# A change to a kernel

A Trainium2 kernel in Tile for eight cores. Each change is traced through the code before it is run; then its result is given, and at the end why.

## The inputs

From the reference program:

~~~python
D_MODEL = 2048
BATCH = 1
SEQ = 256
DEPTH = 1
GLA_HEADS = 4
GLA_DK = D_MODEL // 2 // GLA_HEADS
GLA_DV = D_MODEL // GLA_HEADS
GLA_QK_W = GLA_HEADS * GLA_DK
GLA_V_W = GLA_HEADS * GLA_DV
GLA_LOWRANK = 16
GLA_GATE_NORM = 16.0
GLA_CHUNK = 64
DIL_PATTERNS = ((128, 1), (512, 4), (2048, 16))
DIL_SLOTS = 8
DIL_HEAD_DIM = 128
DIL_W = DIL_SLOTS * DIL_HEAD_DIM
DIL_STEPS = 128
DIL_BLOCK = 128
N_DIL_HEADS = len(DIL_PATTERNS) * DIL_SLOTS
REL_BUCKETS = 32
REL_MAX_DIST = 2048
D_FF = -(-8 * D_MODEL // (3 * 256)) * 256
RMS_EPS = 1e-6
NEG_INF = -1e30
D_IN = 2 * GLA_QK_W + 2 * GLA_V_W + GLA_LOWRANK + 3 * len(DIL_PATTERNS) * DIL_W + 2 * D_MODEL
kernel_name = "hybrid_gla_dilated_gated_merge"
_first_inputs = setup_float32
_narrow_inputs = setup_float32
~~~

The reference program's inputs, by name, type and shape, before any split over the cores:

~~~text
x: bfloat16 [1, 256, 2048]
attn_norm: bfloat16 [1, 2048]
w_in: bfloat16 [1, 2048, 19472]
w_gk_up: bfloat16 [1, 16, 1024]
b_gk: bfloat16 [1, 1024]
gla_norm: bfloat16 [1, 512]
b_gate: bfloat16 [1, 4096]
w_branch_gla: bfloat16 [1, 2048, 2048]
w_branch_dil: bfloat16 [1, 1024, 2048]
w_out: bfloat16 [1, 2048, 2048]
ffn_norm: bfloat16 [1, 2048]
w_ffn_in: bfloat16 [1, 2048, 11264]
w_ffn_out: bfloat16 [1, 5632, 2048]
rel_bias: bfloat16 [32, 24]
final_norm: bfloat16 [2048]
~~~

## The kernel

This version passes the check below.

~~~python
import math
import ml_dtypes
import numpy as np
import concourse.bass as bass
from concourse import mybir
BF = mybir.dt.bfloat16
F32 = mybir.dt.float32
U8 = mybir.dt.uint8
ACTF = mybir.ActivationFunctionType
ALU = mybir.AluOpType
AX = mybir.AxisListType
PE = mybir.EngineType.PE
ENG = {PE, mybir.EngineType.DVE, mybir.EngineType.Activation, mybir.EngineType.Pool}
ALL = ("core_a", "core_b", "hbm")
HEAD = ("core_a", "core_b")
D = 2048
NK = D // 128
FF = 5632
FC = FF // 8
EPS = 1e-6
NEG = -1e30
OFF_K, OFF_V, OFF_G, OFF_LR, OFF_DIL = 1024, 2048, 4096, 6144, 6160
OFF_GA = OFF_DIL + 9 * 1024
OFF_GB = OFF_GA + 2048
DILS = (1, 4, 16)
def input_shard_spec():
    return {
        "w_gk_up": (None, None, HEAD),
        "b_gk": (None, HEAD),
        "gla_norm": (None, "hbm"),
        "w_branch_gla": (None, None, ALL),
        "w_branch_dil": (None, None, ALL),
        "w_out": (None, None, ALL),
        "ffn_norm": (None, ALL),
        "w_ffn_out": (None, None, ALL),
        "final_norm": (ALL,),
    }
def _bucket(dist):
    max_exact = 16
    d = np.maximum(dist, 1).astype(np.float64)
    large = max_exact + (np.log(d / max_exact) / math.log(2048 / max_exact) * 16).astype(np.int64)
    large = np.minimum(large, 31)
    return np.where(dist < max_exact, dist, large).astype(np.int32)
def _onehot():
    t = np.zeros((33, 3, 512), np.float32)
    y = np.arange(512)
    dist = 256 - y
    for g, dil in enumerate(DILS):
        ok = (dist >= 0) & (dist % dil == 0) & (dist <= 128 * dil)
        b = _bucket(np.clip(dist, 0, None))
        for i in range(512):
            t[b[i] if ok[i] else 32, g, i] = 1.0
    return t.reshape(33, 1536).astype(ml_dtypes.bfloat16)
def kernel(tc, ins, outs):
    nc = tc.nc
    out = outs[0]
    V, S, G, T, SY = nc.vector, nc.scalar, nc.gpsimd, nc.tensor, nc.sync
    pid = nc.partition_id()
    hd = pid // 2
    w_in = ins["w_in"][0].rearrange("(k p) c -> p k c", p=128)
    w_fi = ins["w_ffn_in"][0].rearrange("(k p) (t c) -> p k t c", p=128, t=2)
    x_in = ins["x"][0].rearrange("(t p) c -> p t c", p=128)
    c_onehot = nc.inline_tensor(_onehot(), name="c_onehot")
    ident_np = np.eye(128, dtype=np.float32)
    c_idb = nc.inline_tensor(ident_np.astype(ml_dtypes.bfloat16), name="c_idb")
    c_flip = nc.inline_tensor(np.ascontiguousarray(ident_np[::-1]).astype(ml_dtypes.bfloat16), name="c_flip")
    jj, ii = np.meshgrid(np.arange(128), np.arange(128), indexing="ij")
    am = ((jj <= ii) & (jj // 64 == ii // 64)).astype(np.uint8)
    c_am = nc.inline_tensor(np.concatenate([am, am], 1), name="c_am")
    bt_dram = nc.dram_tensor("bt_dram", [1, 1536], BF)
    from contextlib import ExitStack
    sync_dep = mybir.DependencyInfo(mybir.DependencyClass.Sync, mybir.DependencyReason.SCHED_ONLY)
    wq = []
    def wload(out_ap, in_ap, depth=4):
        ins_ = SY.dma_start(out=out_ap, in_=in_ap)
        wq.append(ins_.ins)
        while hold:
            tc.add_manual_dep(ins_.ins, hold.pop().name, sync_dep, reason="held until the exchange is out")
        if depth and len(wq) > depth:
            tc.add_manual_dep(ins_.ins, wq[-1 - depth].name, sync_dep, reason="bounded prefetch")
    hold = []
    def gate_after(i):
        hold.append(i.ins)
    fl = lambda ap: ap.rearrange("p a b -> p (a b)")
    GRP = [list(range(8))]
    HS = [slice(0, 128), slice(128, 256)]
    CH = [(0, 2), (2, 4), (4, 6)]
    es = ExitStack()
    with es:
        P = es.enter_context(tc.sbuf_pool(name="persist", bufs=1))
        WR = es.enter_context(tc.sbuf_pool(name="wreg", bufs=1))
        PS = es.enter_context(tc.psum_pool(name="ps", bufs=1))
        def psum(shape, dt=F32, tag="mm"):
            return PS.tile(shape, dt, name=tag, tag=tag, bufs={"mm": 3, "att": 3, "sc": 1}[tag])
        wQ = WR.tile([128, NK, 256], BF, name="wQ", offset=0)
        wD = WR.tile([128, NK, 1152], BF, name="wD", offset=8192)
        xr = WR.tile([128, 2, D], BF, name="xr", offset=45056)
        wV = WR.tile([128, NK, 256], BF, name="wV", offset=53248)
        wGo = WR.tile([128, NK, 256], BF, name="wGo", offset=61440)
        wF = WR.tile([128, NK, 2 * FC], BF, name="wF", offset=0)
        wX = WR.tile([128, 8, 6, 256], BF, name="wX", offset=45056)
        wG = P.tile([128, NK, 512], BF, name="wG")
        wBd = P.tile([128, 8, 256], BF, name="wBd")
        wBg = P.tile([128, NK, 256], BF, name="wBg")
        wO = P.tile([128, NK, 256], BF, name="wO")
        idb = P.tile([128, 128], BF, name="idb")
        idf = P.tile([128, 128], F32, name="idf")
        vecT = P.tile([128, 32], F32, name="vecT")
        halfb = P.tile([128, 4], F32, name="halfb")
        hgla = P.tile([128, 2], F32, name="hgla")
        hffn = P.tile([128, 2], F32, name="hffn")
        mhalf = P.tile([128, 2], F32, name="mhalf")
        ones_bf = P.tile([128, 1], BF, name="ones_bf")
        gfin = P.tile([128, 256], BF, name="gfin")
        xT = P.tile([128, 2, 256], F32, name="xT")
        xTg = P.tile([128, 2, 256], F32, name="xTg")
        tgate = P.tile([128, 4, 256], BF, name="tgate")
        t1 = P.tile([128, 2, 256], F32, name="t1")
        x1b = P.tile([128, 2, 256], BF, name="x1b")
        stats_all = P.tile([128, 8, 2], F32, name="stats_all")
        lr_all = P.tile([128, 256], BF, name="lr_all")
        qk_all = P.tile([128, 8, 2, 256], BF, name="qk_all")
        rx = P.tile([128, 9, 256], BF, name="rx")
        od_all = P.tile([128, 8, 256], BF, name="od_all")
        og_all = [P.tile([128, 8, 2, 128], BF, name=f"og_all{h}") for h in range(2)]
        cc1 = tc.collective(
            replica_groups=GRP,
            sems=7,
            shared_outs=[stats_all[:], lr_all[:], qk_all[:], rx[:, 0:8, :], od_all[:]] + [t[:] for t in og_all],
        )
        def sender(cc):
            sems = list(cc.sems)
            def send(dst, src, pat, how="repeat"):
                sm = sems.pop(0)
                cc.remote_dma_broadcast_einops(dst, src, remote_sem=sm, **{how: pat})
                cc.wait_inc(sm, 16, acquire=[dst])
            return send
        with tc.sbuf_pool(name="temps", bufs=1) as A, cc1 as cc, tc.manual_schedule(engines={PE}):
            send = sender(cc)
            hT = A.tile([128, NK, 256], BF, name="hT")
            f2k = lambda name, shape: A.tile(shape, F32, name=name, tag="f2k", bufs=5)
            def x_load(q):
                SY.dma_start(out=xr[:, :, q * 512 : q * 512 + 512], in_=x_in[:, :, q * 512 : q * 512 + 512])
            def col_load(dst, base, n, step, depth=4):
                for k0 in range(0, NK, step):
                    ks = slice(k0, k0 + step)
                    wload(dst[:, ks, :], w_in[:, ks, bass.ds(base, n)], depth)
            S.dma_start(out=idb[:], in_=c_idb[:, :])
            vecA = A.tile([16, 128], BF, name="vecA")
            S.dma_start(out=vecA[:], in_=ins["attn_norm"][0].rearrange("(r c) -> r c", c=128))
            x_load(0)
            x_load(1)
            wload(wQ[:, 0:8, :], w_in[:, 0:8, bass.ds(pid * 256, 256)])
            x_load(2)
            x_load(3)
            wload(wQ[:, 8:16, :], w_in[:, 8:16, bass.ds(pid * 256, 256)])
            wlr = A.tile([128, 2, 16], BF, name="wlr")
            SY.dma_start(out=wlr[:], in_=w_in[:, bass.ds(pid * 2, 2), OFF_LR : OFF_LR + 16])
            for c0, n, step in ((0, 256, 8), (256, 256, 8), (512, 256, 8), (768, 384, 4)):
                col_load(wD[:, :, c0 : c0 + n], pid * 1152 + OFF_DIL + c0, n, step)
            col_load(wV, pid * 256 + OFF_V, 256, 8)
            xo = A.tile([128, 2, 256], BF, name="xo")
            SY.dma_start(out=xo[:], in_=x_in[:, :, bass.ds(pid * 256, 256)])
            col_load(wGo, pid * 256 + OFF_G, 256, 8)
            for j, base in enumerate((OFF_GA, OFF_GB)):
                col_load(wG[:, :, j * 256 : j * 256 + 256], pid * 256 + base, 256, 8)
            V.memset(mhalf[:], -0.5)
            V.memset(ones_bf[:], 1.0)
            warm = A.tile([128, 128], BF, name="warm")
            V.memset(warm[:], 0.5)
            scm = f2k("scm", [128, 8, 64])
            G.memset(scm[:], 1.0)
            G.memset(scm[:, :, 0:1], 0.0)
            pw = psum([128, 128], tag="sc")
            for i in range(36):
                T.matmul(pw[:], lhsT=warm[:], rhs=warm[:], start=True, stop=True)
            pv = psum([128, 16], BF, tag="sc")
            T.transpose(pv[:], vecA[:], idb[0:16, 0:16])
            V.tensor_copy(vecT[:, 0:16], pv[:])
            def x_transpose(q4):
                pt = psum([128, 4, 256], BF, tag="mm")
                kt = q4 * 4
                for j in range(4):
                    for t in range(2):
                        T.transpose(pt[:, j, t * 128 : t * 128 + 128], xr[:, t, (kt + j) * 128 : (kt + j) * 128 + 128], idb[:])
                V.tensor_tensor(hT[:, kt : kt + 2, :], pt[:, 0:2, :], vecT[:, kt : kt + 2].unsqueeze(2).to_broadcast([128, 2, 256]), ALU.mult)
                for j in (2, 3):
                    S.activation(hT[:, kt + j, :], pt[:, j, :], ACTF.Copy, scale=vecT[:, kt + j : kt + j + 1])
            def proj(ps_ap, wt, ks=range(NK)):
                for kt in ks:
                    T.matmul(ps_ap, lhsT=wt(kt), rhs=hT[:, kt, :], start=kt == 0, stop=kt == NK - 1)
            def proj_tok(ps_ap, t, wt):
                for kt in range(NK):
                    T.matmul(ps_ap, lhsT=hT[:, kt, t * 128 : t * 128 + 128], rhs=wt(kt), start=kt == 0, stop=kt == NK - 1)
            pq = [psum([128, 256], tag="att") for _ in range(2)]
            x_transpose(0)
            x_transpose(1)
            def qk(ks):
                for d in range(2):
                    proj(pq[d][:], lambda kt: wQ[:, kt, d * 128 : d * 128 + 128], ks)
            qk(range(0, 4))
            x_transpose(2)
            qk(range(4, 8))
            x_transpose(3)
            V.tensor_copy(idf[:], idb[:])
            ss = A.tile([128, 2], F32, name="ss")
            junk = A.tile([128, 8, 256], BF, name="junk", tag="u4")
            junk2 = A.tile([128, 8, 256], BF, name="junk2", tag="z4")
            S.activation(fl(junk[:]), xr[:, 0, :], ACTF.Square, accum_out=ss[:, 0:1])
            V.scalar_tensor_tensor(fl(junk2[:]), xr[:, 1, :], 1.0, xr[:, 1, :], ALU.mult, ALU.mult, accum_out=ss[:, 1:2])
            hown = A.tile([128, 2, 256], BF, name="hown")
            V.tensor_copy(hown[:], hT[:, bass.ds(pid * 2, 2), :])
            ms = A.tile([128, 2], F32, name="ms")
            V.tensor_scalar(ms[:], ss[:], 1.0 / D, EPS, ALU.mult, ALU.add)
            rs = A.tile([128, 2], F32, name="rs")
            G.tensor_tensor(rs[:], ms[:], mhalf[:], ALU.pow)
            qk(range(8, 16))
            qk_sb = A.tile([128, 2, 256], BF, name="qk_sb")
            S.copy(qk_sb[:, 0, :], pq[0][:])
            V.tensor_copy(qk_sb[:, 1, :], pq[1][:])
            send(qk_all[:], qk_sb[:], "R p v f -> S p R v f")
            plr = psum([16, 256], tag="att")
            for j in range(2):
                T.matmul(plr[:], lhsT=wlr[:, j, :], rhs=hown[:, j, :], start=j == 0, stop=j == 1)
            lr = A.tile([16, 256], BF, name="lr")
            V.tensor_copy(lr[:], plr[:])
            send(lr_all[:], lr[:], "R p f -> S (R p) f")
            wgk = A.tile([128, 256], BF, name="wgk")
            for r in range(8):
                G.dma_start(out=wgk[r * 16 : r * 16 + 16, :], in_=ins["w_gk_up"][0])
            vecs = A.tile([10, 128], BF, name="vecs")
            G.dma_start(out=vecs[8:10, :], in_=ins["b_gk"][0].rearrange("(r c) -> r c", c=128))
            G.dma_start(out=vecs[0:2, :], in_=ins["gla_norm"][0].rearrange("(r c) -> r c", c=128))
            G.dma_start(out=vecs[2:4, :], in_=ins["ffn_norm"][0].rearrange("(r c) -> r c", c=128))
            bgv = ins["b_gate"][0].rearrange("(t r c) -> t r c", t=2, c=128)
            G.dma_start(out=vecs[4:6, :], in_=bgv[0, bass.ds(pid * 2, 2), :])
            G.dma_start(out=vecs[6:8, :], in_=bgv[1, bass.ds(pid * 2, 2), :])
            rbt = A.tile([33, 3], BF, name="rbt")
            G.memset(rbt[:], NEG)
            rbv = ins["rel_bias"].rearrange("b (g s) -> b g s", s=8)
            G.dma_start(out=rbt[0:32, :].unsqueeze(2), in_=rbv[:, :, bass.ds(pid, 1)])
            onehot = A.tile([33, 1536], BF, name="onehot")
            G.dma_start(out=onehot[:], in_=c_onehot[:, :])
            flip = A.tile([128, 128], BF, name="flip")
            G.dma_start(out=flip[:], in_=c_flip[:, :])
            amask = A.tile([128, 2, 128], U8, name="amask")
            G.dma_start(out=fl(amask[:]), in_=c_am[:, :])
            prx = psum([128, 2, 128], tag="sc")
            for t in range(2):
                T.matmul(prx[:, t, :], lhsT=rs[:, t : t + 1].to_broadcast([128, 128]), rhs=idf[:], start=True, stop=True)
            rbx = A.tile([128, 1, 256], F32, name="rbx")
            V.tensor_copy(rbx[:, 0, :], fl(prx[:]))
            rbx2 = rbx[:].to_broadcast([128, 2, 256])
            us = A.tile([128, 8, 256], BF, name="us", tag="u4")
            def unit_out(i, pd):
                dst = rx[:, 8, :] if i == 8 else us[:, bass.ds((pid + i) % 8, 1), :].rearrange("p a b -> p (a b)")
                V.tensor_tensor(dst, pd[:], rbx[:, 0, :], ALU.mult)
            def unit(i):
                pd = psum([128, 256])
                proj(pd[:], lambda kt: wD[:, kt, i * 128 : i * 128 + 128])
                unit_out(i, pd)
            pd2 = [psum([128, 256]) for _ in range(2)]
            for ks in (range(0, 8), range(8, 16)):
                for i in range(2):
                    proj(pd2[i][:], lambda kt: wD[:, kt, i * 128 : i * 128 + 128], ks)
            for i in range(2):
                unit_out(i, pd2[i])
            pv2 = psum([128, 10], BF, tag="sc")
            T.transpose(pv2[:], vecs[:], idb[0:10, 0:10])
            V.tensor_copy(vecT[:, 16:26], pv2[:])
            V.tensor_scalar(halfb[:], vecT[:, 20:24], 0.5, None, ALU.mult)
            V.tensor_scalar(hgla[:], vecT[:, 16:18], 0.5, None, ALU.mult)
            V.tensor_scalar(hffn[:], vecT[:, 18:20], 0.5, None, ALU.mult)
            unit(2)
            pg = psum([128, 2, 256], tag="att")
            for d in range(2):
                T.matmul(pg[:, d, :], lhsT=wgk[:, d * 128 : d * 128 + 128], rhs=lr_all[:], start=True, stop=True)
            gl = f2k("gl", [128, 2, 256])
            V.tensor_tensor(gl[:], pg[:], rbx2, ALU.mult)
            t_abs = f2k("t_abs", [128, 512])
            for d in range(2):
                S.activation(t_abs[:, d * 256 : d * 256 + 256], gl[:, d, :], ACTF.Abs, bias=vecT[:, 24 + d : 25 + d])
            S.activation(t_abs[:], t_abs[:], ACTF.Exp, scale=-1.0)
            S.activation(t_abs[:], t_abs[:], ACTF.Ln, bias=1.0)
            for d in range(2):
                V.tensor_scalar(gl[:, d, :], gl[:, d, :], vecT[:, 24 + d : 25 + d], 0.0, ALU.add, ALU.min)
            V.tensor_tensor(t_abs[:], fl(gl[:]), t_abs[:], ALU.subtract)
            unit(3)
            bcum = f2k("bcum", [128, 512])
            V.tensor_tensor_scan(bcum[:], fl(scm[:]), t_abs[:], 0.0, ALU.mult, ALU.add)
            eb = f2k("eb", [128, 2, 256])
            S.activation(fl(eb[:]), bcum[:], ACTF.Exp, scale=1.0 / 16)
            enb = f2k("enb", [128, 2, 256])
            S.activation(fl(enb[:]), bcum[:], ACTF.Exp, scale=-1.0 / 16)
            unit(4)
            brow = A.tile([1, 3, 512], BF, name="brow")
            for g in range(3):
                pr = psum([1, 512], tag="att")
                T.matmul(pr[:], lhsT=rbt[:, g : g + 1], rhs=onehot[:, g * 512 : g * 512 + 512], start=True, stop=True)
                S.copy(brow[:, g, :], pr[:])
            G.dma_start(out=bt_dram[:, :], in_=fl(brow[:]))
            BT = A.tile([128, 3, 256], BF, name="BT")
            G.dma_start(out=BT[:], in_=bass.AP(bt_dram, 1, [[1, 128], [512, 3], [1, 256]]))
            ebr = f2k("ebr", [128, 2, 256])
            V.scalar_tensor_tensor(ebr[:], eb[:], 1.0 / 16, rbx2, ALU.mult, ALU.mult)
            G.tensor_tensor(enb[:], enb[:], rbx2, ALU.mult)
            qe = A.tile([128, 2, 256], BF, name="qe")
            V.tensor_tensor(qe[:], qk_all[:, bass.ds(hd, 1), :, :].rearrange("p a b c -> p (a b) c"), ebr[:], ALU.mult)
            unit(5)
            ke = A.tile([128, 2, 256], BF, name="ke")
            V.tensor_tensor(ke[:], qk_all[:, bass.ds(hd + 4, 1), :, :].rearrange("p a b c -> p (a b) c"), enb[:], ALU.mult)
            kte = A.tile([128, 8, 64], BF, name="kte")
            ebc = eb[:].rearrange("p d (c i) -> p (d c) i", i=64)
            V.tensor_tensor(kte[:], ke[:].rearrange("p d (c i) -> p (d c) i", i=64), ebc[:, :, 63:64].to_broadcast([128, 8, 64]), ALU.mult)
            unit(6)
            unit(7)
            send(rx[:, 0:8, :], us[:], "R p S f -> S p R f", "rearrange")
            unit(8)
            for hk in range(2):
                ks = slice(hk * 8, hk * 8 + 8)
                wload(wBg[:, ks], ins["w_branch_gla"][0].rearrange("(k p) c -> p k c", p=128)[:, ks])
            wload(wBd[:], ins["w_branch_dil"][0].rearrange("(k p) c -> p k c", p=128))
            for hk in range(2):
                ks = slice(hk * 8, hk * 8 + 8)
                wload(wO[:, ks], ins["w_out"][0].rearrange("(k p) c -> p k c", p=128)[:, ks])
            for k4 in range(0, NK, 4):
                ks = slice(k4, k4 + 4)
                wload(wF[:, ks, 0:256], w_fi[:, ks, 0, bass.ds(pid * FC + 64, 256)])
                wload(wF[:, ks, 704:1024], w_fi[:, ks, 1, bass.ds(pid * FC, 320)])
            pvv = psum([128, 2, 256])
            v_sb = A.tile([128, 2, 256], BF, name="v_sb")
            for t in range(2):
                proj_tok(pvv[:, t, :], t, lambda kt: wV[:, kt, :])
            for t in range(2):
                S.activation(v_sb[:, t, :], pvv[:, t, :], ACTF.Copy, scale=rs[:, t : t + 1])
            zz = A.tile([128, 9, 256], BF, name="zz", tag="z4")
            sc = 128.0**-0.5
            for b in (0, 1, 3, 4, 6, 7, 2, 5, 8):
                idx = (b + 9 - (pid < b) * 1 + (pid == b - 1) * (9 - b)) % 9 if b else 0
                src = rx[:, 0, :] if b == 0 else rx[:, bass.ds(idx, 1), :].rearrange("p a b -> p (a b)")
                if b % 3 == 0:
                    V.tensor_scalar(zz[:, b, :], src, sc, None, ALU.mult)
                else:
                    V.tensor_copy(zz[:, b, :], src)
            p_n = [None, None]
            def scores(qi):
                nj = 128 * (qi + 1)
                psc = psum([128, 4, 256], tag="sc")
                for g in range(3):
                    T.matmul(psc[:, g, 0:nj], lhsT=flip[:], rhs=BT[:, g, 256 - nj : 256], start=True, stop=False)
                    T.matmul(psc[:, g, 0:nj], lhsT=zz[:, 3 * g, qi * 128 : qi * 128 + 128], rhs=zz[:, 3 * g + 1, 0:nj], start=False, stop=True)
                mx = A.tile([128, 1], F32, name=f"mx{qi}")
                V.tensor_reduce(mx[:], psc[:, 0:3, 0:nj], AX.XY, ALU.max, negate=True)
                pe_ = A.tile([128, 3, nj], BF, name=f"p{qi}")
                ls = A.tile([128, 1], F32, name=f"ls{qi}")
                S.activation(pe_[:], psc[:, 0:3, 0:nj], ACTF.Exp, bias=mx[:], accum_out=ls[:])
                rl = A.tile([128, 1], F32, name=f"rl{qi}")
                V.reciprocal(rl[:], ls[:])
                V.tensor_scalar(fl(pe_[:]), fl(pe_[:]), rl[:], None, ALU.mult)
                p_n[qi] = pe_
            ktT = A.tile([128, 2, 256], BF, name="ktT")
            pkt = psum([128, 2, 256], BF, tag="att")
            ktef = kte[:].rearrange("p (d c) i -> p d (c i)", d=2)
            for t in range(2):
                for d in range(2):
                    T.transpose(pkt[:, t, d * 128 : d * 128 + 128], ktef[:, d, t * 128 : t * 128 + 128], idb[:])
            S.copy(fl(ktT[:]), fl(pkt[:]))
            att = A.tile([128, 2, 128], BF, name="att")
            G.memset(att[:], 0.0)
            pa = psum([128, 2, 128], tag="att")
            for t in range(2):
                for d in range(2):
                    T.matmul(pa[:, t, :], lhsT=ke[:, d, t * 128 : t * 128 + 128], rhs=qe[:, d, t * 128 : t * 128 + 128], start=d == 0, stop=d == 1)
            V.copy_predicated(att[:], amask[:], pa[:])
            scores(1)
            St = A.tile([128, 3, 2, 256], BF, name="St")
            def state(c):
                t, r0 = c // 2, (c % 2) * 64
                pst = psum([128, 2, 256], tag="att")
                for d in range(2):
                    T.matmul(
                        pst[:, d, :],
                        lhsT=ktT[r0 : r0 + 64, t, d * 128 : d * 128 + 128],
                        rhs=v_sb[r0 : r0 + 64, t, :],
                        start=True,
                        stop=True,
                    )
                if c == 0:
                    V.tensor_copy(fl(St[:, 0]), fl(pst[:]))
                else:
                    for d in range(2):
                        V.scalar_tensor_tensor(St[:, c, d], St[:, c - 1, d], ebc[:, d * 4 + c, 63:64], pst[:, d], ALU.mult, ALU.add)
            pgo = psum([128, 2, 256])
            proj(pgo[:, 0, :], lambda kt: wGo[:, kt, 0:128])
            scores(0)
            for c in range(3):
                state(c)
            pvt = psum([128, 2, 3, 128], BF, tag="att")
            for g in range(3):
                for t in range(2):
                    T.transpose(pvt[:, t, g, :], zz[:, 3 * g + 2, t * 128 : t * 128 + 128], idb[:])
            vd = A.tile([128, 2, 3, 128], BF, name="vd")
            S.copy(vd[:].rearrange("p a b c -> p (a b c)"), pvt[:].rearrange("p a b c -> p (a b c)"))
            proj(pgo[:, 1, :], lambda kt: wGo[:, kt, 128:256])
            ug = f2k("ug", [128, 2, 256])
            V.tensor_tensor(ug[:], pgo[:], rbx2, ALU.mult)
            tg = A.tile([128, 2, 256], BF, name="tg")
            S.activation(fl(tg[:]), fl(ug[:]), ACTF.Tanh, scale=0.5)
            sg = ug
            V.scalar_tensor_tensor(fl(sg[:]), fl(tg[:]), 1.0, fl(ug[:]), ALU.add, ALU.mult)
            ppt = psum([128, 9, 128], BF, tag="sc")
            pT = A.tile([128, 9, 128], BF, name="pT")
            for g in range(3):
                for jt in range(2):
                    T.transpose(ppt[:, 3 + g * 2 + jt, :], p_n[1][:, g, jt * 128 : jt * 128 + 128], idb[:])
            V.tensor_copy(fl(pT[:, 3:9, :]), fl(ppt[:, 3:9, :]))
            for g in range(3):
                T.transpose(ppt[:, g, :], p_n[0][:, g, :], idb[:])
            V.tensor_copy(pT[:, 0:3, :], ppt[:, 0:3, :])
            po = [psum([128, 2, 128], tag="att") for _ in range(2)]
            for t in range(2):
                for vt in range(2):
                    c0 = 2 * t
                    T.matmul(po[t][:, vt, :], lhsT=v_sb[:, t, vt * 128 : vt * 128 + 128], rhs=att[:, t, :], start=True, stop=False)
                    for c in (c0, c0 + 1):
                        if c == 0:
                            continue
                        for d in range(2):
                            T.matmul(
                                po[t][:, vt, (c % 2) * 64 : (c % 2) * 64 + 64],
                                lhsT=St[:, c - 1, d, vt * 128 : vt * 128 + 128],
                                rhs=qe[:, d, c * 64 : c * 64 + 64],
                                start=False,
                                stop=c == c0 + 1 and d == 1,
                            )
            sqo = A.tile([128, 2, 2, 128], BF, name="sqo")
            og1 = f2k("og1", [128, 2, 256])
            for t in range(2):
                S.activation(fl(sqo[:, t]), fl(po[t][:]), ACTF.Square)
                for vt in range(2):
                    V.scalar_tensor_tensor(
                        og1[:, vt, t * 128 : t * 128 + 128], po[t][:, vt, :], hgla[:, vt : vt + 1], sg[:, vt, t * 128 : t * 128 + 128], ALU.mult, ALU.mult
                    )
            pod = psum([128, 256], tag="att")
            for g in range(3):
                for jt in range(2):
                    T.matmul(pod[:, 128:256], lhsT=vd[:, jt, g, :], rhs=pT[:, 3 + g * 2 + jt, :], start=g == 0 and jt == 0, stop=g == 2 and jt == 1)
            for g in range(3):
                T.matmul(pod[:, 0:128], lhsT=vd[:, 0, g, :], rhs=pT[:, g, :], start=g == 0, stop=g == 2)
            od = A.tile([128, 256], BF, name="od")
            V.tensor_copy(od[:], pod[:])
            pss = psum([128, 2], tag="att")
            for t in range(2):
                for vt in range(2):
                    T.matmul(pss[:, t : t + 1], lhsT=sqo[:, t, vt, :], rhs=ones_bf[:], start=vt == 0, stop=vt == 1)
            st = A.tile([128, 2], F32, name="st")
            V.tensor_copy(st[:], pss[:])
            send(stats_all[:], st[:], "R p f -> S p R f")
            send(od_all[:], od[:], "R p f -> S p R f")
            def gate(j):
                pga = psum([128, 2, 256])
                for ct in range(2):
                    proj(pga[:, ct, :], lambda kt: wG[:, kt, j * 256 + ct * 128 : 128 + j * 256 + ct * 128])
                uga = f2k("uga", [128, 2, 256])
                V.tensor_tensor(uga[:], pga[:], rbx2, ALU.mult)
                for ct in range(2):
                    S.activation(tgate[:, 2 * j + ct, :], uga[:, ct, :], ACTF.Tanh, scale=0.5, bias=halfb[:, 2 * j + ct : 2 * j + ct + 1])
            gate(1)
            px = psum([128, 2, 256], BF, tag="att")
            for ct in range(2):
                for t in range(2):
                    T.transpose(px[:, ct, t * 128 : t * 128 + 128], xo[:, t, ct * 128 : ct * 128 + 128], idb[:])
            S.copy(fl(xT[:]), fl(px[:]))
            st2 = A.tile([128, 2, 1], F32, name="st2")
            hp = stats_all[:, bass.ds(hd * 2, 2), :].rearrange("p r t -> p t r")
            V.tensor_reduce(st2[:], hp, AX.X, ALU.add)
            st3 = A.tile([128, 2], F32, name="st3")
            V.tensor_scalar(st3[:], st2[:, :, 0], 1.0 / 512, EPS, ALU.mult, ALU.add)
            rg = A.tile([128, 2], F32, name="rg")
            G.tensor_tensor(rg[:], st3[:], mhalf[:], ALU.pow)
            prb = psum([128, 2, 128], tag="att")
            for t in range(2):
                T.matmul(prb[:, t, :], lhsT=rg[:, t : t + 1].to_broadcast([128, 128]), rhs=idf[:], start=True, stop=True)
            for t in range(2):
                og = A.tile([128, 2, 128], BF, name=f"og{t}")
                V.tensor_tensor(og[:], og1[:, :, HS[t]], prb[:, t : t + 1, :].to_broadcast([128, 2, 128]), ALU.mult)
                send(og_all[t][:], og[:], "R p v f -> S p R v f")
            for ct in range(2):
                V.tensor_scalar(xTg[:, ct, :], xT[:, ct, :], vecT[:, 18 + ct : 19 + ct], None, ALU.mult)
            gate(0)
        with tc.sbuf_pool(name="ffn", bufs=1, reuse_waits="tile") as Fp:
            m_all = [Fp.tile([128, 8, 2, 128], BF, name=f"m_all{h}") for h in range(2)]
            x1_all = [Fp.tile([128, 8, 2, 128], BF, name=f"x1_all{h}") for h in range(2)]
            sq_all = [Fp.tile([128, 8], F32, name=f"sq_all{h}") for h in range(2)]
            h_all = [[Fp.tile([128, 8, b - a, 128], BF, name=f"h_all{h}{a}") for a, b in CH] for h in range(2)]
            x2_all = [Fp.tile([128, 8], F32, name=f"x2s{h}") for h in range(2)]
            y_all = [Fp.tile([128, 8, 256], BF, name=f"y_all{h}") for h in range(2)]
            cc2 = tc.collective(
                replica_groups=GRP,
                sems=17,
                shared_outs=[t[:] for t in m_all + x1_all + sq_all] + [t[:] for hh in h_all for t in hh] + [t[:] for t in x2_all] + [t[:] for t in y_all],
                stream="ffn",
            )
            with cc2 as cc, tc.manual_schedule(engines=ENG):
                send = sender(cc)
                branch_gla_done = []
                def branch_dil(h):
                    pb = psum([128, 2, 128], tag="att")
                    for ct in range(2):
                        for k in range(8):
                            T.matmul(pb[:, ct, :], lhsT=wBd[:, k, ct * 128 : ct * 128 + 128], rhs=od_all[:, k, HS[h]], start=k == 0, stop=k == 7)
                    V.scalar_tensor_tensor(t1[:, :, HS[h]], tgate[:, 2:4, HS[h]], 1.0, pb[:], ALU.add, ALU.mult)
                def branch_gla(h):
                    pb = psum([128, 2, 128])
                    for ct in range(2):
                        for k in range(16):
                            T.matmul(pb[:, ct, :], lhsT=wBg[:, k, ct * 128 : ct * 128 + 128], rhs=og_all[h][:, k // 2, k % 2, :], start=k == 0, stop=k == 15)
                    t2 = Fp.tile([128, 2, 128], F32, name=f"t2{h}")
                    V.scalar_tensor_tensor(t2[:], tgate[:, 0:2, HS[h]], 1.0, pb[:], ALU.add, ALU.mult)
                    mm = Fp.tile([128, 2, 128], BF, name=f"mm{h}")
                    branch_gla_done.append(V.tensor_tensor(mm[:], t1[:, :, HS[h]], t2[:], ALU.add))
                    send(m_all[h][:], mm[:], "R p v f -> S p R v f")
                branch_dil(0)
                branch_gla(0)
                gate_after(branch_gla_done[0])
                for k4 in range(0, NK, 4):
                    ks = slice(k4, k4 + 4)
                    wload(wF[:, ks, 256:640], w_fi[:, ks, 0, bass.ds(pid * FC + 320, 384)])
                    wload(wF[:, ks, 1024:1408], w_fi[:, ks, 1, bass.ds(pid * FC + 320, 384)])
                wload(wF[:, :, 640:704], w_fi[:, :, 0, bass.ds(pid * FC, 64)])
                branch_dil(1)
                branch_gla(1)
                x1qs = []
                for h in range(2):
                    pb = psum([128, 2, 128])
                    for ct in range(2):
                        for k in range(16):
                            T.matmul(pb[:, ct, :], lhsT=wO[:, k, ct * 128 : ct * 128 + 128], rhs=m_all[h][:, k // 2, k % 2, :], start=k == 0, stop=k == 15)
                    xg = Fp.tile([128, 2, 128], BF, name=f"xg{h}")
                    for ct in range(2):
                        V.scalar_tensor_tensor(xg[:, ct, :], pb[:, ct, :], hffn[:, ct : ct + 1], xTg[:, ct, HS[h]], ALU.mult, ALU.add)
                    send(x1_all[h][:], xg[:], "R p v f -> S p R v f")
                    x1f = Fp.tile([128, 2, 128], F32, name=f"x1f{h}")
                    x1s = V.scalar_tensor_tensor(x1f[:], pb[:], 0.5, xT[:, :, HS[h]], ALU.mult, ALU.add)
                    x1q = Fp.tile([128, 2, 128], BF, name=f"x1q{h}")
                    S.activation(fl(x1q[:]), fl(x1f[:]), ACTF.Square)
                    S.copy(x1b[:, :, HS[h]], x1f[:])
                    x1qs.append(x1q)
                    if h == 1:
                        gate_after(x1s)
                        wfo = ins["w_ffn_out"][0]
                        for r in range(8):
                            wload(
                                wX[:, r, 0:5, :],
                                wfo[r * FC + 64 : r * FC + 704, :].rearrange("(j p) c -> p j c", p=128),
                            )
                        wload(wX[0:64, :, 5, :], wfo.rearrange("(r q) c -> q r c", q=FC)[0:64])
                        SY.dma_start(out=gfin[:], in_=ins["final_norm"][:].partition_broadcast(128))
                for h in range(2):
                    pq1 = psum([128, 1], tag="att")
                    for ct in range(2):
                        T.matmul(pq1[:], lhsT=x1qs[h][:, ct, :], rhs=ones_bf[:], start=ct == 0, stop=ct == 1)
                    q1 = Fp.tile([128, 1], F32, name=f"q1{h}")
                    S.copy(q1[:], pq1[:])
                    send(sq_all[h][:].unsqueeze(2), q1[:], "R p f -> S p R f")
                def ffn_in(h, ci, rb):
                    a, b = CH[ci]
                    hf = Fp.tile([128, b - a, 128], BF, name=f"hf{h}{a}")
                    if b == 6:
                        V.memset(hf[64:128, 1, :], 0.0)
                    for j in range(a, b):
                        pgu = psum([128, 2, 128])
                        if j < 5:
                            for q in range(2):
                                for k in range(NK):
                                    T.matmul(
                                        pgu[:, q, :],
                                        lhsT=wF[:, k, q * 768 + j * 128 : q * 768 + j * 128 + 128],
                                        rhs=x1_all[h][:, k // 2, k % 2, :],
                                        start=k == 0,
                                        stop=k == NK - 1,
                                    )
                            n = 128
                        else:
                            for k in range(NK):
                                T.matmul(pgu[:, 0, :], lhsT=wF[:, k, 640:768], rhs=x1_all[h][:, k // 2, k % 2, :], start=k == 0, stop=k == NK - 1)
                            n = 64
                        if rb is None:
                            r2 = Fp.tile([128, 1], F32, name=f"r2{h}")
                            V.tensor_reduce(r2[:], sq_all[h][:], AX.X, ALU.add)
                            V.tensor_scalar(r2[:], r2[:], 1.0 / D, EPS, ALU.mult, ALU.add)
                            r3 = Fp.tile([128, 1], F32, name=f"r3{h}")
                            G.tensor_tensor(r3[:], r2[:], mhalf[:, 0:1], ALU.pow)
                            prs = psum([128, 128], tag="att")
                            T.matmul(prs[:], lhsT=r3[:].to_broadcast([128, 128]), rhs=idf[:], start=True, stop=True)
                            rb = Fp.tile([128, 1, 128], F32, name=f"rb{h}")
                            S.copy(rb[:, 0, :], prs[:])
                        u = Fp.tile([128, 2, 128], F32, name="u", bufs=2)
                        th = Fp.tile([128, 128], F32, name="th", bufs=2)
                        if n == 128:
                            V.tensor_tensor(u[:], pgu[:], rb[:].to_broadcast([128, 2, 128]), ALU.mult)
                        else:
                            V.tensor_tensor(u[0:n, 0, :], pgu[0:n, 0, :], rb[0:n, 0, :], ALU.mult)
                            V.tensor_tensor(u[0:n, 1, :], pgu[n:128, 0, :], rb[n:128, 0, :], ALU.mult)
                        S.activation(th[0:n], u[0:n, 0, :], ACTF.Tanh, scale=0.5)
                        V.scalar_tensor_tensor(th[0:n], th[0:n], 1.0, u[0:n, 0, :], ALU.add, ALU.mult)
                        V.scalar_tensor_tensor(hf[0:n, j - a, :], th[0:n], 0.5, u[0:n, 1, :], ALU.mult, ALU.mult)
                    send(h_all[h][ci][:], hf[:], "R p v f -> S p R v f")
                    return rb
                rb = [None, None]
                for ci in range(3):
                    for h in range(2):
                        rb[h] = ffn_in(h, ci, rb[h])
                def ffn_out(pf_ap, h, c0, n, tag):
                    for ct in range(c0 // 128, (c0 + n) // 128):
                        T.matmul(pf_ap[:, ct * 128 - c0 : ct * 128 - c0 + 128], lhsT=x1b[:, ct, HS[h]], rhs=idb[:], start=ct == c0 // 128, stop=False, skip_group_check=True)
                    for ci, (a, b) in enumerate(CH):
                        for j in range(a, b):
                            m = 128 if j < 5 else 64
                            for r in range(8):
                                T.matmul(pf_ap, lhsT=h_all[h][ci][0:m, r, j - a, :], rhs=wX[0:m, r, j, c0 : c0 + n], start=False, stop=j == 5 and r == 7, skip_group_check=True)
                def tail_send(h, q, c0, n, pf, s2, last):
                    jk = Fp.tile([128, n], BF, name=f"jk{h}{q}")
                    S.activation(jk[:], pf[:], ACTF.Square, accum_out=s2[:, q : q + 1])
                    xw = Fp.tile([128, n], BF, name=f"xw{h}{q}")
                    if last:
                        if q:
                            V.tensor_tensor(s2[:, 0:1], s2[:, 0:1], s2[:, 1:2], ALU.add)
                        send(x2_all[h][:].unsqueeze(2), s2[:, 0:1], "R p f -> S p R f")
                    V.tensor_tensor(xw[:], pf[:], gfin[:, c0 : c0 + n], ALU.mult)
                    send(y_all[h][:, :, c0 : c0 + n], xw[:], "R p f -> S p R f")
                def finish(h):
                    r2 = Fp.tile([128, 1], F32, name=f"e2{h}")
                    V.tensor_reduce(r2[:], x2_all[h][:], AX.X, ALU.add)
                    V.tensor_scalar(r2[:], r2[:], 1.0 / D, EPS, ALU.mult, ALU.add)
                    r3 = Fp.tile([128, 1], F32, name=f"e3{h}")
                    G.tensor_tensor(r3[:], r2[:], mhalf[:, 0:1], ALU.pow)
                    for q in range(2):
                        y = fl(y_all[h][:, 4 * q : 4 * q + 4, :])
                        V.tensor_scalar(y, y, r3[:], None, ALU.mult)
                        SY.dma_start(out=out[0, HS[h], q * 1024 : q * 1024 + 1024], in_=y)
                s20 = Fp.tile([128, 1], F32, name="s20")
                s21 = Fp.tile([128, 2], F32, name="s21")
                pf0 = psum([128, 256])
                ffn_out(pf0[:], 0, 0, 256, 0)
                tail_send(0, 0, 0, 256, pf0, s20, True)
                pf1 = psum([128, 128])
                ffn_out(pf1[:], 1, 0, 128, 0)
                tail_send(1, 0, 0, 128, pf1, s21, False)
                finish(0)
                pf2 = psum([128, 128])
                ffn_out(pf2[:], 1, 128, 128, 1)
                tail_send(1, 1, 128, 128, pf2, s21, True)
                finish(1)
~~~

## The check

Each version is built for the chip and then run in the instruction-level simulator with its race detector on. The run must end, and the outputs must be finite and agree with the reference within bounds. A version can fail by a data race, a semaphore race, a deadlock, NaN or inf, wrong values, a read of memory that it has not written, or a refusal by the build. The simulator fills memory that was never written with NaN and refuses most reads of bytes that still belong to an earlier tile. Tile gives a tile its slot at its first write; tiles of one tag take their slots in the order in which the code first writes them, while other ready work may be reordered; a deadlock over slots is found when the kernel is built.

## Change 1, to the kernel above

~~~diff
--- before.py
+++ after.py
@@ -71,7 +71,7 @@
     from contextlib import ExitStack
     sync_dep = mybir.DependencyInfo(mybir.DependencyClass.Sync, mybir.DependencyReason.SCHED_ONLY)
     wq = []
-    def wload(out_ap, in_ap, depth=4):
+    def wload(out_ap, in_ap, depth=3):
         ins_ = SY.dma_start(out=out_ap, in_=in_ap)
         wq.append(ins_.ins)
         while hold:
@@ -135,16 +135,17 @@
                 cc.remote_dma_broadcast_einops(dst, src, remote_sem=sm, **{how: pat})
                 cc.wait_inc(sm, 16, acquire=[dst])
             return send
-        with tc.sbuf_pool(name="temps", bufs=1) as A, cc1 as cc, tc.manual_schedule(engines={PE}):
+        with tc.sbuf_pool(name="temps", bufs=1) as A, cc1 as cc, tc.manual_schedule(engines=ENG):
             send = sender(cc)
             hT = A.tile([128, NK, 256], BF, name="hT")
             f2k = lambda name, shape: A.tile(shape, F32, name=name, tag="f2k", bufs=5)
             def x_load(q):
                 SY.dma_start(out=xr[:, :, q * 512 : q * 512 + 512], in_=x_in[:, :, q * 512 : q * 512 + 512])
-            def col_load(dst, base, n, step, depth=4):
+            def col_load(dst, base, n, step, depth=3):
                 for k0 in range(0, NK, step):
                     ks = slice(k0, k0 + step)
                     wload(dst[:, ks, :], w_in[:, ks, bass.ds(base, n)], depth)
+                    between()
             S.dma_start(out=idb[:], in_=c_idb[:, :])
             vecA = A.tile([16, 128], BF, name="vecA")
             S.dma_start(out=vecA[:], in_=ins["attn_norm"][0].rearrange("(r c) -> r c", c=128))
@@ -156,6 +157,12 @@
             wload(wQ[:, 8:16, :], w_in[:, 8:16, bass.ds(pid * 256, 256)])
             wlr = A.tile([128, 2, 16], BF, name="wlr")
             SY.dma_start(out=wlr[:], in_=w_in[:, bass.ds(pid * 2, 2), OFF_LR : OFF_LR + 16])
+            wgk = A.tile([128, 256], BF, name="wgk")
+            tiny = list(range(8))
+            def between():
+                for r in tiny[:2]:
+                    SY.dma_start(out=wgk[r * 16 : r * 16 + 16, :], in_=ins["w_gk_up"][0])
+                del tiny[:2]
             for c0, n, step in ((0, 256, 8), (256, 256, 8), (512, 256, 8), (768, 384, 4)):
                 col_load(wD[:, :, c0 : c0 + n], pid * 1152 + OFF_DIL + c0, n, step)
             col_load(wV, pid * 256 + OFF_V, 256, 8)
@@ -164,6 +171,19 @@
             col_load(wGo, pid * 256 + OFF_G, 256, 8)
             for j, base in enumerate((OFF_GA, OFF_GB)):
                 col_load(wG[:, :, j * 256 : j * 256 + 256], pid * 256 + base, 256, 8)
+            rbt = A.tile([33, 3], BF, name="rbt")
+            G.memset(rbt[:], NEG)
+            rbv = ins["rel_bias"].rearrange("b (g s) -> b g s", s=8)
+            G.dma_start(out=rbt[0:32, :].unsqueeze(2), in_=rbv[:, :, bass.ds(pid, 1)])
+            onehot = A.tile([33, 1536], BF, name="onehot")
+            G.dma_start(out=onehot[:], in_=c_onehot[:, :])
+            vecs = A.tile([10, 128], BF, name="vecs")
+            G.dma_start(out=vecs[8:10, :], in_=ins["b_gk"][0].rearrange("(r c) -> r c", c=128))
+            G.dma_start(out=vecs[0:2, :], in_=ins["gla_norm"][0].rearrange("(r c) -> r c", c=128))
+            G.dma_start(out=vecs[2:4, :], in_=ins["ffn_norm"][0].rearrange("(r c) -> r c", c=128))
+            bgv = ins["b_gate"][0].rearrange("(t r c) -> t r c", t=2, c=128)
+            G.dma_start(out=vecs[4:6, :], in_=bgv[0, bass.ds(pid * 2, 2), :])
+            G.dma_start(out=vecs[6:8, :], in_=bgv[1, bass.ds(pid * 2, 2), :])
             V.memset(mhalf[:], -0.5)
             V.memset(ones_bf[:], 1.0)
             warm = A.tile([128, 128], BF, name="warm")
@@ -187,8 +207,11 @@
                 for j in (2, 3):
                     S.activation(hT[:, kt + j, :], pt[:, j, :], ACTF.Copy, scale=vecT[:, kt + j : kt + j + 1])
             def proj(ps_ap, wt, ks=range(NK)):
+                first = None
                 for kt in ks:
-                    T.matmul(ps_ap, lhsT=wt(kt), rhs=hT[:, kt, :], start=kt == 0, stop=kt == NK - 1)
+                    mi = T.matmul(ps_ap, lhsT=wt(kt), rhs=hT[:, kt, :], start=kt == 0, stop=kt == NK - 1)
+                    first = first or mi
+                return first
             def proj_tok(ps_ap, t, wt):
                 for kt in range(NK):
                     T.matmul(ps_ap, lhsT=hT[:, kt, t * 128 : t * 128 + 128], rhs=wt(kt), start=kt == 0, stop=kt == NK - 1)
@@ -225,32 +248,10 @@
             lr = A.tile([16, 256], BF, name="lr")
             V.tensor_copy(lr[:], plr[:])
             send(lr_all[:], lr[:], "R p f -> S (R p) f")
-            wgk = A.tile([128, 256], BF, name="wgk")
-            for r in range(8):
-                G.dma_start(out=wgk[r * 16 : r * 16 + 16, :], in_=ins["w_gk_up"][0])
-            vecs = A.tile([10, 128], BF, name="vecs")
-            G.dma_start(out=vecs[8:10, :], in_=ins["b_gk"][0].rearrange("(r c) -> r c", c=128))
-            G.dma_start(out=vecs[0:2, :], in_=ins["gla_norm"][0].rearrange("(r c) -> r c", c=128))
-            G.dma_start(out=vecs[2:4, :], in_=ins["ffn_norm"][0].rearrange("(r c) -> r c", c=128))
-            bgv = ins["b_gate"][0].rearrange("(t r c) -> t r c", t=2, c=128)
-            G.dma_start(out=vecs[4:6, :], in_=bgv[0, bass.ds(pid * 2, 2), :])
-            G.dma_start(out=vecs[6:8, :], in_=bgv[1, bass.ds(pid * 2, 2), :])
-            rbt = A.tile([33, 3], BF, name="rbt")
-            G.memset(rbt[:], NEG)
-            rbv = ins["rel_bias"].rearrange("b (g s) -> b g s", s=8)
-            G.dma_start(out=rbt[0:32, :].unsqueeze(2), in_=rbv[:, :, bass.ds(pid, 1)])
-            onehot = A.tile([33, 1536], BF, name="onehot")
-            G.dma_start(out=onehot[:], in_=c_onehot[:, :])
             flip = A.tile([128, 128], BF, name="flip")
             G.dma_start(out=flip[:], in_=c_flip[:, :])
             amask = A.tile([128, 2, 128], U8, name="amask")
             G.dma_start(out=fl(amask[:]), in_=c_am[:, :])
-            prx = psum([128, 2, 128], tag="sc")
-            for t in range(2):
-                T.matmul(prx[:, t, :], lhsT=rs[:, t : t + 1].to_broadcast([128, 128]), rhs=idf[:], start=True, stop=True)
-            rbx = A.tile([128, 1, 256], F32, name="rbx")
-            V.tensor_copy(rbx[:, 0, :], fl(prx[:]))
-            rbx2 = rbx[:].to_broadcast([128, 2, 256])
             us = A.tile([128, 8, 256], BF, name="us", tag="u4")
             def unit_out(i, pd):
                 dst = rx[:, 8, :] if i == 8 else us[:, bass.ds((pid + i) % 8, 1), :].rearrange("p a b -> p (a b)")
@@ -263,8 +264,22 @@
             for ks in (range(0, 8), range(8, 16)):
                 for i in range(2):
                     proj(pd2[i][:], lambda kt: wD[:, kt, i * 128 : i * 128 + 128], ks)
+            prx = psum([128, 2, 128], tag="sc")
+            for t in range(2):
+                T.matmul(prx[:, t, :], lhsT=rs[:, t : t + 1].to_broadcast([128, 128]), rhs=idf[:], start=True, stop=True)
+            rbx = A.tile([128, 1, 256], F32, name="rbx")
+            V.tensor_copy(rbx[:, 0, :], fl(prx[:]))
+            rbx2 = rbx[:].to_broadcast([128, 2, 256])
             for i in range(2):
                 unit_out(i, pd2[i])
+            brow = A.tile([1, 3, 512], BF, name="brow")
+            for g in range(3):
+                pr = psum([1, 512], tag="att")
+                T.matmul(pr[:], lhsT=rbt[:, g : g + 1], rhs=onehot[:, g * 512 : g * 512 + 512], start=True, stop=True)
+                S.copy(brow[:, g, :], pr[:])
+            G.dma_start(out=bt_dram[:, :], in_=fl(brow[:]))
+            BT = A.tile([128, 3, 256], BF, name="BT")
+            G.dma_start(out=BT[:], in_=bass.AP(bt_dram, 1, [[1, 128], [512, 3], [1, 256]]))
             pv2 = psum([128, 10], BF, tag="sc")
             T.transpose(pv2[:], vecs[:], idb[0:10, 0:10])
             V.tensor_copy(vecT[:, 16:26], pv2[:])
@@ -293,17 +308,9 @@
             enb = f2k("enb", [128, 2, 256])
             S.activation(fl(enb[:]), bcum[:], ACTF.Exp, scale=-1.0 / 16)
             unit(4)
-            brow = A.tile([1, 3, 512], BF, name="brow")
-            for g in range(3):
-                pr = psum([1, 512], tag="att")
-                T.matmul(pr[:], lhsT=rbt[:, g : g + 1], rhs=onehot[:, g * 512 : g * 512 + 512], start=True, stop=True)
-                S.copy(brow[:, g, :], pr[:])
-            G.dma_start(out=bt_dram[:, :], in_=fl(brow[:]))
-            BT = A.tile([128, 3, 256], BF, name="BT")
-            G.dma_start(out=BT[:], in_=bass.AP(bt_dram, 1, [[1, 128], [512, 3], [1, 256]]))
             ebr = f2k("ebr", [128, 2, 256])
             V.scalar_tensor_tensor(ebr[:], eb[:], 1.0 / 16, rbx2, ALU.mult, ALU.mult)
-            G.tensor_tensor(enb[:], enb[:], rbx2, ALU.mult)
+            V.tensor_tensor(enb[:], enb[:], rbx2, ALU.mult)
             qe = A.tile([128, 2, 256], BF, name="qe")
             V.tensor_tensor(qe[:], qk_all[:, bass.ds(hd, 1), :, :].rearrange("p a b c -> p (a b) c"), ebr[:], ALU.mult)
             unit(5)
@@ -372,6 +379,8 @@
                 for d in range(2):
                     T.matmul(pa[:, t, :], lhsT=ke[:, d, t * 128 : t * 128 + 128], rhs=qe[:, d, t * 128 : t * 128 + 128], start=d == 0, stop=d == 1)
             V.copy_predicated(att[:], amask[:], pa[:])
+            pgo = psum([128, 2, 256])
+            proj(pgo[:, 0, :], lambda kt: wGo[:, kt, 0:128])
             scores(1)
             St = A.tile([128, 3, 2, 256], BF, name="St")
             def state(c):
@@ -390,8 +399,6 @@
                 else:
                     for d in range(2):
                         V.scalar_tensor_tensor(St[:, c, d], St[:, c - 1, d], ebc[:, d * 4 + c, 63:64], pst[:, d], ALU.mult, ALU.add)
-            pgo = psum([128, 2, 256])
-            proj(pgo[:, 0, :], lambda kt: wGo[:, kt, 0:128])
             scores(0)
             for c in range(3):
                 state(c)
@@ -457,10 +464,20 @@
             V.tensor_copy(st[:], pss[:])
             send(stats_all[:], st[:], "R p f -> S p R f")
             send(od_all[:], od[:], "R p f -> S p R f")
+            def late_f(k4):
+                ks = slice(k4, k4 + 4)
+                wload(wF[:, ks, 256:640], w_fi[:, ks, 0, bass.ds(pid * FC + 320, 384)])
+                wload(wF[:, ks, 1024:1408], w_fi[:, ks, 1, bass.ds(pid * FC + 320, 384)])
             def gate(j):
                 pga = psum([128, 2, 256])
                 for ct in range(2):
-                    proj(pga[:, ct, :], lambda kt: wG[:, kt, j * 256 + ct * 128 : 128 + j * 256 + ct * 128])
+                    gmm = proj(pga[:, ct, :], lambda kt: wG[:, kt, j * 256 + ct * 128 : 128 + j * 256 + ct * 128])
+                    if ct == 0:
+                        gate_after(gmm)
+                        late_f(8 - 8 * j)
+                        late_f(12 - 8 * j)
+                        if j == 0:
+                            wload(wF[:, :, 640:704], w_fi[:, :, 0, bass.ds(pid * FC, 64)])
                 uga = f2k("uga", [128, 2, 256])
                 V.tensor_tensor(uga[:], pga[:], rbx2, ALU.mult)
                 for ct in range(2):
@@ -522,12 +539,6 @@
                     send(m_all[h][:], mm[:], "R p v f -> S p R v f")
                 branch_dil(0)
                 branch_gla(0)
-                gate_after(branch_gla_done[0])
-                for k4 in range(0, NK, 4):
-                    ks = slice(k4, k4 + 4)
-                    wload(wF[:, ks, 256:640], w_fi[:, ks, 0, bass.ds(pid * FC + 320, 384)])
-                    wload(wF[:, ks, 1024:1408], w_fi[:, ks, 1, bass.ds(pid * FC + 320, 384)])
-                wload(wF[:, :, 640:704], w_fi[:, :, 0, bass.ds(pid * FC, 64)])
                 branch_dil(1)
                 branch_gla(1)
                 x1qs = []
~~~

### Trace

**Step 1. The diff in order.**
- `wload` and `col_load`: default depth 4 becomes 3, which alters the manual edges between weight DMAs.
- First section: `manual_schedule(engines={PE})` becomes `ENG`, so PE, DVE, Activation and Pool keep code order there.
- `col_load` calls `between()`. The eight `wgk` loads move from `G` to `SY`, two per call.
- `rbt`, `onehot`, `vecs` and their Pool DMAs move ahead of the first memsets.
- `proj` returns its first matmul.
- `prx`/`rbx`/`rbx2` move behind the `pd2` matmuls (tag "sc").
- `brow`, `pr` ("att"), `bt_dram` and `BT` move up, before `pv2`.
- The `enb` multiply moves from `G` to `V`.
- `pgo` and its first half move before `scores(1)` (tag "mm").
- - `late_f`: the loads of `wF` columns 256:640, 1024:1408 and 640:704 move from the second section into `gate(j)`, the first load of each call held behind a gate matmul.

**Step 2. Depth.** After the append, `wq[-1 - depth]` is taken when `len(wq) > depth`. For the 4th load that is `wq[-4]`, load 0; for the 5th, load 1. Each edge points at an older DMA. `col_load` passes 3 explicitly. No edge points forward.

**Step 3. `between` by hand.** `col_load` names `between` and is defined first, yet its first call is in the `wD` loop, after `def between()`. `wload(wQ...)` does not go through `col_load`. The first `wD` group has step 8, so two trips: rows r=0,1, then r=2,3. The second group gives 4,5, then 6,7. From the fifth call on, `tiny` is empty and the loop does nothing. Rows 0 to 127 of `wgk` are all written, 16 at a time. The reader is `lhsT=wgk[:, d * 128 ...]` for `pg`, much later in code. Source and destination keep their dtype, so no cast arises; the Trainium skill's DMA page ties casts to GpSimd, and none is needed on SP.

**Step 4. Moved small loads.** `rbt`: `G.memset(rbt[:], NEG)` writes 33 rows, then the DMA overwrites 0:32, a tracked overlap on one tile. `vecs` rows are 8:10, 0:2, 2:4, 4:6 and 6:8, all ten, before `T.transpose(pv2[:], vecs[:], ...)`. `bgv` and `rbv` are defined before use. `flip` and `amask` stay put and are read later, by `scores` and `copy_predicated`. The tile set in `temps` is unchanged, so space does not grow.

**Step 5. Can fixed order on four engines hang?** Each tile wait must point backwards in code. Tag "f2k", five slots: `scm`, `gl`, `t_abs`, `bcum`, `eb` fill them. `enb` is sixth; `scm` was last read by the scan before it. `ebr` is seventh; `gl` was last read by the subtract and `t_abs` by the scan. `ug` follows with `bcum` free as well. For `og1`, the last users of `enb` (`ke`) and `ebr` (`qe`) are behind. `uga` in `gate(1)` needs one slot while `og1` is live: `eb` was last read in `kte` and `state(2)`, both earlier. The second `uga` is alike. Tags "u4" and "z4": `us` follows the `junk` activation; `zz` follows `junk2`.

**Step 6. PSUM tags in fixed order.** "sc", one slot of `[128,4,256]` F32, 4 KiB or two banks: `pw`, `pv`, `prx`, `pv2`, `psc(1)`, `psc(0)`, `ppt`. `prx` is read by `V.tensor_copy(rbx...)` before `pv2` is written. `psc(1)` is read by the max and the Exp inside its own call. "att", three slots, in the first section: the `pq` pair is read by the `qk_sb` copies, `plr` by `lr`; three `pr` tiles each have an `S.copy` directly after; then `pg`, `pkt`, `pa`, `pst`, `pvt`, the `po` pair, `pod`, `pss`, `px`, `prb`. `po` is read by `sqo` and `og1` before `pod` and `pss`. "mm", three slots: `pd2` takes two, and both `unit_out` calls precede `unit(2)`. Total is 3+3+2 = 8 banks, as before. No wait points forward.

**Step 7. `rbx` under its name.** `unit_out` reads `rbx`, but its first call, `unit_out(i, pd2[i])`, comes after `rbx = A.tile` and its copy. `rbx2` is first used by `gl`. The `prx` matmuls need `rs` from Pool, which lies behind the Pool memsets and DMAs in code and waits on nothing later.

**Step 8. Sends in fixed order.** Does a wait in `send` block something a peer needs? `send` issues the broadcast before `cc.wait_inc(sm, 16, acquire=[dst])`, and every core runs one code. Each send's source (`qk_sb`, `lr`, `us`, `st`, `od`, `og`) is produced earlier in code, so peers reach send n having needed only waits before n. Seven sends take seven sems: qk, lr, rx, stats, od and og twice. The second section already uses the same `ENG` with the same helper. The engine carrying the wait is not printed, but the argument holds for any.

**Step 9. `bt_dram`.** `brow` is written by three `S.copy`; the Pool DMA writes all 1536 elements; `BT` reads from offset 1 up to 1+127+1024+255 = 1407, in bounds. Does queue order suffice? The Trainium skill's DMA page says two DMAs through one queue are not ordered and a completion wait is needed. Tile tracks the read after write on the DRAM tensor and emits semaphores; both accesses name `bt_dram`. The move alters neither.

**Step 10. `enb` on VectorE.** All fp32, SBUF, start partition 0, output equal to input 0 element for element. `rbx2` is a zero-step broadcast read. Legal, and `ke` reads it afterwards on DVE with a Tile dependency.

**Step 11. `pgo` early.** `wGo` is loaded by then and `hT` is complete. Group `pgo[:, 0]` closes with kt=15 before `pgo[:, 1]` starts in the same 2 KiB bank. The second start clears bits, not data, so half 0 survives. In between, no "mm" tile is requested.

**Step 12. `late_f`.** `wF` covers bytes 0 to 45056, over `wQ` (0 to 8192) and `wD` (8192 to 45056). Their last readers are `qk(range(8, 16))` and `unit(8)`. `wF` already had its first write after `unit(8)`, which carries the reuse wait; the late columns are written behind that in code. `gate(1)`: k4 = 0 and 4. `gate(0)`: 8 and 12, then 640:704 over all kt. With early columns 0:256 and 704:1024, the whole 1408 is covered once, before `ffn_in`. Could the hold be circular? The DMA waits for `gmm`, the kt=0 gate matmul, which needs only `wG` and `hT`. `gmm` is a real instruction since the first trip of the loop, kt=0, sets `first`, and `hold` is emptied by the next `wload`. Later `gate_after(x1s)` meets an empty list.

**Step 13. Forecast.** Nothing found survives as a fault. The riskiest new access is the early write of the late `wF` columns over `wD`; it closes on `unit(8)` and the first `wF` write standing ahead of it. The residual risk is fixed order on Pool around the unprinted placement of `wait_inc`, where every traced dependency points backwards. The version is expected to pass.

Verdict before the run: it passes the check (chance of passing: 88 in 100).

### Result

The version passed the check.

## Why change 1 passed

A near version read memory that it had not written, or went out of bounds:

~~~text
concourse.bass_interp.WorkerFailure: Worker process crashed during simulation: 1 (exit code 1), 2 (exit code 1), 3 (exit code 1), 4 (exit code 1), 5 (exit code 1), 6 (exit code 1), 7 (exit code 1), 8 (exit code 1)
Worker 1 raised ValueError: wgk_193: access pattern [[4096, 8], [1, 4096]] at element offset 0, with 2-byte elements, spans bytes [0, 8192) of each partition, counted from the tensor's first byte there, but the tensor's bytes there are [0, 512). On trn2 a run past the end does not wrap into the next partition: it lands on whatever is allocated after the tensor in the same one. Keep the access inside the tensor, or allocate one tensor that covers the whole range
[cut]
~~~

From that version to this one:

~~~diff
--- before.py
+++ after.py
@@ -146,4 +146,5 @@
                     ks = slice(k0, k0 + step)
                     wload(dst[:, ks, :], w_in[:, ks, bass.ds(base, n)], depth)
+                    between()
             S.dma_start(out=idb[:], in_=c_idb[:, :])
             vecA = A.tile([16, 128], BF, name="vecA")
@@ -157,4 +158,10 @@
             wlr = A.tile([128, 2, 16], BF, name="wlr")
             SY.dma_start(out=wlr[:], in_=w_in[:, bass.ds(pid * 2, 2), OFF_LR : OFF_LR + 16])
+            wgk = A.tile([128, 256], BF, name="wgk")
+            tiny = list(range(8))
+            def between():
+                for r in tiny[:2]:
+                    SY.dma_start(out=wgk[r * 16 : r * 16 + 16, :], in_=ins["w_gk_up"][0])
+                del tiny[:2]
             for c0, n, step in ((0, 256, 8), (256, 256, 8), (512, 256, 8), (768, 384, 4)):
                 col_load(wD[:, :, c0 : c0 + n], pid * 1152 + OFF_DIL + c0, n, step)
@@ -178,6 +185,4 @@
             G.dma_start(out=vecs[4:6, :], in_=bgv[0, bass.ds(pid * 2, 2), :])
             G.dma_start(out=vecs[6:8, :], in_=bgv[1, bass.ds(pid * 2, 2), :])
-            wgk = A.tile([128, 256], BF, name="wgk")
-            G.dma_start(out=wgk[:].rearrange("(r p) f -> r p f", r=8), in_=ins["w_gk_up"][0].unsqueeze(0).to_broadcast([8, 16, 256]))
             V.memset(mhalf[:], -0.5)
             V.memset(ones_bf[:], 1.0)
~~~

The easiest place to break was the fill of `wgk`, a `[128, 256]` BF tile that needs the same 16 rows eight times. The near version did it in one DMA, with destination `wgk[:].rearrange("(r p) f -> r p f", r=8)`. Its dim 0 steps 16 partitions, its second dim steps one partition, and its last dim runs along the row. The message shows the merged pattern `[[4096, 8], [1, 4096]]`: a run of 4096 elements is 8192 bytes, but a partition of the tile holds 256 elements, 512 bytes.

The message says that a run past the tensor's end does not wrap into the next partition. The Trainium skill's DMA page gives the rule behind it: an SBUF-side pattern takes its partition from dim 0, and a later step runs on inside the same partition.

This version writes `wgk[r * 16 : r * 16 + 16, :]` from `ins["w_gk_up"][0]`. Dim 0 is 16 partitions, one row apart, and each run is 512 bytes. `between()` takes two values of `tiny` per call, so the first four calls (two `col_load` groups of step 8) issue r = 0 to 7, which fills partitions 0 to 127 before `lhsT=wgk[...]` is read for `pg`.

The moved `wF` loads hold as well: `wQ` and `wD` (bytes 0 to 45056) have their last readers, `qk(range(8, 16))` and `unit(8)`, earlier in the code.

On a chip. No chip run of this version is shown, and a pass in the simulator leaves that open.

The trace in hindsight. Step 3 decided it: four calls, eight loads, 16 rows each, all 128 partitions written before `pg`. Its row counts are right, though it does not state that dim 0 carries the partitions.

Step 12 is false in "which needs only `wG` and `hT`": the kt=0 matmul also needs a "mm" slot for `pga` and its turn in PE code order. Both depend on earlier instructions, so the hold is still not circular.

Step 8 left open which engine carries `wait_inc`, and step 13 ranked that as the residual risk. By default it executes nothing and holds no engine; later accesses to the acquired buffers wait. That closes the doubt, as the pass agrees.

To carry over. When small DMAs into an SBUF tile are merged into one or split apart, write out the destination's steps: dim 0 must carry the partitions, and each later run must fit in the tile's bytes within one partition. When loads are split over calls to a helper, count the calls before the first read.
